# A change to a kernel

A Trainium2 kernel in raw Bass. Each change is traced through the code before it is run; then its result is given, and at the end why.

## The inputs

From the reference program:

~~~python
D_MODEL = 1024
BATCH = 1
SEQ = 256
DEPTH = 1
HEAD_DIM = 64
RET_W = 3 * D_MODEL // 8
RET_HEADS = RET_W // HEAD_DIM
HGRN_W = 3 * D_MODEL // 8
HGRN_HEADS = HGRN_W // HEAD_DIM
HGRN_DK = HEAD_DIM
GLA_W = D_MODEL // 4
GLA_HEADS = GLA_W // HEAD_DIM
GLA_DK = HEAD_DIM // 2
GLA_QK = GLA_HEADS * GLA_DK
GLA_GATE_RANK = 16
GLA_TAU = 16.0
D_MIX = RET_W + HGRN_W + GLA_W
CHUNK = 64
ROPE_BASE = 10000.0
EPS = 1e-6
F_MIN = 1e-30
N_GROUPS = 4
EXPERTS_PER_GROUP = 8
N_EXPERTS = N_GROUPS * EXPERTS_PER_GROUP
TOP_K_INNER = 2
D_EXPERT = D_MODEL // 4
N_MOD = 6
IN_PROJ_SIZES = (RET_W,) * 4 + (HGRN_W,) * 4 + (GLA_QK, GLA_QK, GLA_W, GLA_W, GLA_GATE_RANK)
IN_PROJ_DIM = sum(IN_PROJ_SIZES)
DEPTH_2 = 2
SSM_EXPAND = 2
SSM_D_INNER = SSM_EXPAND * D_MODEL
SSM_HEAD_DIM = 64
SSM_HEADS = SSM_D_INNER // SSM_HEAD_DIM
SSM_GROUPS = 4
SSM_STATE = 128
SSM_CONV = 4
SSM_CHUNK = 128
SSM_CONV_DIM = SSM_D_INNER + 2 * SSM_GROUPS * SSM_STATE
ATT_HEAD_DIM = 64
REL_BUCKETS = 32
def setup_inputs(seed=0):
    out = dict(first_inputs(seed))
    for name, value in second_inputs(seed + 1).items():
        if name != "x":
            out[name + "_2"] = value
    return out
def setup_inputs(seed=0):
    import zlib
    import numpy as np
    out = dict(_drawn_inputs(seed))
    spreads = {}
    factors = {'norm_mix': 4.782,
     'norm_ffn': 4.519,
     'ret_norm': 6.799,
     'hgrn_norm': 8.0,
     'gla_wa2': 3.099,
     'gla_ba': 6.058,
     'gla_norm': 8.0,
     'router_group_b': 8.0,
     'router_expert_b': 6.1,
     'norm_mix_g_2': 2.903,
     'norm_ffn_g_2': 3.069,
     'hy_conv_b_2': 8.0,
     'hy_d_skip_2': 32.8,
     'hy_ssm_norm_g_2': 4.72,
     'rel_table_2': 8.0,
     'cv_b_pw1_2': 8.0,
     'cv_b_dw_2': 8.0,
     'cv_ln_g_2': 5.306,
     'cv_ln_b_2': 31.939,
     'cv_b_pw2_2': 23.661}
    for name, (base, spread) in spreads.items():
        noise = np.random.default_rng([zlib.crc32(name.encode()), seed]).standard_normal(out[name].shape)
        drawn = base * np.exp(spread * noise) if base else spread * noise
        out[name] = jnp.asarray(drawn.astype(out[name].dtype))
    for name, factor in factors.items():
        out[name] = (out[name] * factor).astype(out[name].dtype)
    return out
~~~

## The kernel

This version passes the check below. Parts that the changes do not touch are left out, as marked.

~~~python
from contextlib import ExitStack
import concourse.bass as bass
from concourse import mybir
F32 = mybir.dt.float32
I32 = mybir.dt.int32
ALU = mybir.AluOpType
ACT = mybir.ActivationFunctionType
AX = mybir.AxisListType
ds = bass.ds
P = 128
D = 1024
S = 256
TT = S // P
KT = D // P
HD = 64
CW = 256
# ... lines 17 to 20 left out
EARLY = RING + EXTRA + 1 + MORE
EPS = 1e-6
F_MIN = 1e-30
RET_W, HGRN_W, GLA_W = 384, 384, 256
RET_H, HGRN_H, GLA_H, GLA_DK = 6, 6, 4, 32
# ... lines 26 to 28 left out
GROUPS, PER_GROUP, EXPERTS, SLOTS = 4, 8, 32, 32
LEVELS = 8
SSM_IN, SSM_H, SSM_G, STATE, CONV = 2048, 32, 4, 128, 4
XBC = SSM_IN + 2 * SSM_G * STATE
XT = XBC // P
ATT_G, KV_H, BUCKETS = 3, 16, 32
TAPS = 31
FFN_CHUNKS = 2816 // CW
# ... lines 37 to 39 left out
        self.sem, self.n = sem, 0
# ... lines 41 to 44 left out
def _program(nc, t, out, top):
    serial = [0]
    phase_sems = []
    def lasting_sem(name):
        return top.enter_context(nc.semaphore(name))
    def pool_dma_sem(name):
        serial[0] += 1
        return top.enter_context(nc.semaphore(f"{name}_{serial[0]}"))
    def sem(name):
        serial[0] += 1
        scope = ExitStack()
        s = scope.enter_context(nc.semaphore(f"{name}_{serial[0]}"))
        phase_sems.append((scope, s))
        return s
# ... lines 59 to 66 left out
        for scope, _ in reversed(old):
            scope.close()
    def sb(scope, name, shape, dt=F32, side=None):
        serial[0] += 1
        return scope.enter_context(nc.sbuf_tensor(f"{name}_{serial[0]}", shape, dt, side=side))
    def bc(ap, axis, n):
        v = ap.unsqueeze(axis)
        shape = list(v.shape)
        shape[axis] = n
        return v.broadcast_to(shape)
    ring = sb(top, "ring", [P, RING, 8 * CW])
    X = sb(top, "X", [P, TT, D])
    HT = sb(top, "HT", [P, KT, S])
    ident = sb(top, "ident", [P, P])
    ones = sb(top, "ones", [P, P])
    pairs = sb(top, "pairs", [P, 384])
    mod = sb(top, "mod", [P, 4, KT])
    gate_a = sb(top, "gate_a", [P, D])
    gate_b = sb(top, "gate_b", [P, D])
    mod_next = sb(top, "mod_next", [P, 2, KT])
    stat = sb(top, "stat", [P, 16])
    PS = top.enter_context(nc.psum_tensor("PS", [P, 8, 512], F32))
    landed = [lasting_sem(f"landed{i}") for i in range(EARLY)]
    used = lasting_sem("used")
    dve_step = Marks(lasting_sem("dve_step"))
    pool_step = Marks(lasting_sem("pool_step"))
    def stepper(eng, marks):
        def step(ins):
            marks.n += 1
            ins.then_inc(marks.sem, 1)
            eng.wait_ge(marks.sem, marks.n)
# ... lines 98 to 103 left out
    def kp(w, c0):
        return w.rearrange("(k p) n -> p k n", p=P)[:, :, ds(c0, CW)]
# ... lines 106 to 114 left out
    segs = {}
    def segment(name, sources):
        segs[name] = Segment(name, len(stream), len(sources))
        stream.extend(sources)
    def expert_order(n):
        order = [("g", 0), ("u", 0)]
# ... lines 121 to 139 left out
    segment("w_in", [pk(wi, c * CW) for c in WORDER])
    segment("w_out", [t["w_out"][0][kh * 512:(kh + 1) * 512, nh * 512:(nh + 1) * 512].rearrange("(k p) n -> p k n", p=P)
                      for kh in range(2) for nh in range(2)])
    def last_downs(half, pair):
        rows = t["expert_w_down"][0].rearrange("e (f p) n -> p (e f) n", p=P)
        return rows[:, ds(2 * (EXPERTS - QUAD + 2 * pair), 4), half * 512:(half + 1) * 512]
    segment("moe", [moe_source(k, QUAD * q + e) for q in range(QUADS) for k, e in QUAD_ORDER
                    if (q, k) != (QUADS - 1, "d")] + [last_downs(h, p) for h in range(2) for p in range(2)])
    XORDER = (8, 9, 10, 11, 0, 1, 2, 3, 4, 5, 6, 7)
    hy_out = t["hy_w_out"][0]
    segment("hy_x", [pk(hi, HY_X + c * CW) for c in XORDER])
    segment("hy_k", [pk(hi, HY_K + c * CW) for c in range(4)])
# ... lines 152 to 158 stand in the diff
    segment("ffn1", [ffn_source(1)(k, e) for k, e in expert_order(FFN_CHUNKS)])
    sent = [0]
    extra, more = [None], [None]
    def slot_of(n):
        j = n - segs["moe"].base
        if 0 <= j < QC * QUADS:
            place = j % EARLY
            return place if place >= RING else (segs["moe"].base + place) % RING
        return n % RING
    slots, before, turns, last_in = [], [], [], {}
    for n in range(len(stream)):
        slots.append(slot_of(n))
        before.append(last_in.get(slots[n]))
        turns.append(1 if before[n] is None else turns[before[n]] + 1)
        last_in[slots[n]] = n
    def slot_tile(n):
        if slots[n] == HT_PLACE:
# ... lines 176 to 179 left out
    def send(sp, source, n):
        if before[n] is not None:
            sp.wait_ge(used, before[n] + 1)
        shape = source.shape
        dst = slot_tile(n).rearrange("p (a b) -> p a b", b=shape[2])
        sp.dma_start(dst, source).then_inc(landed[slots[n]], 16)
# ... lines 186 to 195 left out
    def arrive(pe, n):
        pe.wait_ge(landed[slots[n]], 16 * turns[n])
    def w_slot(n, b=CW):
        return slot_tile(n).rearrange("p (a b) -> p a b", b=b)
    tok = lambda ap: ap.rearrange("(t p) n -> p t n", p=P)
    def carve(slab, at, shape):
        n = 1
        for d in shape:
            n *= d
        v = slab[:, at:at + n]
        names = "abcd"[:len(shape)]
        if len(shape) == 1:
            return v
        return v.rearrange("p (" + " ".join(names) + ") -> p " + " ".join(names),
                           **dict(zip(names[1:], shape[1:])))
# ... lines 211 to 220 left out
    with ExitStack() as scope:
# ... lines 222 to 230 left out
        w1 = carve(rope, 4 * RET_W, [3, S])
# ... lines 232 to 322 left out
        in_1, summed, rows_1, rows_ok, cols_1, cols_ok, in_2, summed_2, dec_in = (
# ... lines 324 to 327 left out
        evac, g_low, lowc, g_gate, y_ready, e_ready, ln_ready, a_ready = (
# ... lines 329 to 334 left out
        squared, meaned, rooted, inv, normed, gated = (sem("o_sq"), sem("o_mean"), sem("o_root"), sem("o_inv"),
# ... lines 336 to 338 left out
        def level_factors(eng, step, m, l, free=None):
            if free is not None:
                eng.wait_ge(gsc, free + l + 1)
# ... lines 342 to 352 left out
            if l < LEVELS:
                last = lambda h: half(a, h)[:, :, b - 1:b].broadcast_to([P, n, b])
                step(eng.tensor_tensor(half(u, 0), half(u, 0), last(1), ALU.mult))
                step(eng.tensor_tensor(half(a, 1), half(a, 1), last(0), ALU.mult))
        with nc.allow_non_contiguous_dma(reason="a few small vectors"), nc.Block() as block:
# ... lines 358 to 478 left out
            def _(pe):
# ... lines 480 to 533 left out
                def out_quarter(j):
# ... lines 535 to 537 left out
                    order = (3, 0, 1, 2) if part == 0 else (0, 1, 2, 3)
# ... lines 539 to 688 left out
            def _(act):
# ... lines 690 to 707 left out
                def evacuate(s):
                    act.wait_ge(used, s + 1)
                    bank = PS[:, s % 2, :]
# ... lines 711 to 780 left out
            def _(dve):
# ... lines 782 to 858 left out
                def rotate(i, part):
# ... lines 860 to 862 left out
                    if part == 0:
                        for a in range(2):
                            last = dve.tensor_tensor(c4[:, :, a, :], qk[:, :, a, :], bc(angle[:, 5, i, :], 1, 2 * RET_H), ALU.mult)
                        for a in range(2):
                            last = dve.tensor_tensor(s4[:, :, a, :], qk[:, :, a, :], bc(angle[:, 4, i, :], 1, 2 * RET_H), ALU.mult)
# ... lines 868 to 965 left out
                for g in range(4):
# ... lines 967 to 974 left out
                    xc = X[:, i, nh * 512:(nh + 1) * 512]
# ... lines 976 to 978 left out
    with ExitStack() as scope:
# ... lines 980 to 1001 left out
        ys, silu = carve(rows_work[:], 0, [D]), carve(rows_work[:], D, [CW])
# ... lines 1003 to 1012 left out
        x_turned, xt_dve, xt_act, wr_ok, made, squared, meaned, rooted, normed = (
# ... lines 1014 to 1029 left out
        base = segs["moe"].base
# ... lines 1031 to 1034 left out
        def item(q, kind, e):
# ... lines 1036 to 1038 left out
        with nc.Block() as block:
# ... lines 1040 to 1251 left out
            def _(dve):
# ... lines 1253 to 1260 left out
                dve.tensor_reduce(shift_sum[:], wr_t.rearrange("p k n -> p n k"), AX.X, ALU.add).then_inc(wr_ok, 1)
                dve.wait_ge(squared, TT)
                dve.tensor_scalar(stat[:, 2:4], stat[:, 0:2], 1.0 / D, EPS, ALU.mult, ALU.add).then_inc(meaned, 1)
                dve.wait_ge(rooted, 1)
                step(dve.reciprocal(stat[:, 6:8], stat[:, 4:6]))
                for i in range(TT):
                    dve.tensor_scalar(xn[:, i], X[:, i, :].rearrange("p (m k) -> p k m", k=KT), stat[:, 6 + i:7 + i], None, ALU.mult).then_inc(normed, 1)
# ... lines 1268 to 1275 left out
                dve.tensor_tensor(g4[:, 0], gl, bc(s1[:, 0, :], 2, GROUPS), ALU.subtract).then_inc(xin, 1)
# ... lines 1277 to 1282 left out
                for i in range(TT):
                    last = dve.tensor_tensor(em[:, i, :].rearrange("p (g e) -> p g e", g=GROUPS),
# ... lines 1285 to 1287 left out
                for i in range(TT):
                    last = dve.tensor_reduce(e8[:, 0, i, :], em[:, i, :].rearrange("p (g e) -> p e g", g=GROUPS),
# ... lines 1290 to 1296 left out
                dve.tensor_tensor(s1[:, 6, :], s1[:, 5, :], s1[:, 4, :], ALU.subtract).then_inc(xin, 1)
                first_of_equals(e8[:, 3], s1[:, 5, :], PER_GROUP, e8[:, 1], s1[:, 1, :], e8[:, 4])
                step(dve.tensor_tensor(e8[:, 1], e8[:, 2], e8[:, 4], ALU.add))
                for i in range(TT):
                    last = dve.tensor_tensor(member[:, i, :].rearrange("p (g e) -> p g e", g=GROUPS),
                                             bc(g4[:, 2, i, :], 2, PER_GROUP), bc(e8[:, 1, i, :], 1, GROUPS), ALU.mult)
                last.then_inc(ranked, 1)
# ... lines 1304 to 1314 left out
                for i in range(TT):
                    last = dve.tensor_tensor(em[:, i, :].rearrange("p (g e) -> p g e", g=GROUPS),
# ... lines 1317 to 1342 left out
                def make_rows(q):
                    for half in range(2):
                        dve.wait_ge(gathered, q * 2 + half + 1)
                        for k in range(4):
                            c = 4 * half + k
                            last = dve.tensor_scalar(hs[:, c, :], PS[:, half, k * P:(k + 1) * P], scale[:, c:c + 1],
                                                     shift[:, c:c + 1], ALU.mult, ALU.add)
                        last.then_inc(hs_ready, 1)
# ... lines 1351 to 1353 left out
                def gate_rows(q):
                    dve.wait_ge(used, item(q, "d", QUAD - 1) + 1)
# ... lines 1356 to 1377 left out
                for h in range(2):
                    dve.wait_ge(used, item(QUADS - 1, "d", 2 * h + 1) + 1)
                    part = slice(h * 512, (h + 1) * 512)
                    dve.tensor_tensor(ys[:, part], PS[:, 4 + h, :], gate_b[:, part], ALU.mult).then_inc(y_moved, 1)
# ... lines 1382 to 1388 left out
                with if_some(dve):
# ... lines 1390 to 1398 left out
                    with dve.Fori(0, EXPERTS) as e:
# ... lines 1400 to 1406 left out
                        dve.tensor_tensor(rest_gated, PS[:, 4:8, :].rearrange("p (i h) n -> p i (h n)", i=TT),
                                          bc(gate_b[:], 1, TT), ALU.mult).then_inc(weighted_out, 1)
                        dve.wait_ge(weighted_out, e + 1)
                        dve.tensor_tensor(X[:], X[:], rest_gated, ALU.add).then_inc(rest_added, 1)
# ... lines 1411 to 1424 left out
    with ExitStack() as scope:
        YT = sb(scope, "y_T", [P, 3 * KT, S])
        KTT = sb(scope, "att_k", [P, KT, S])
        V = sb(scope, "att_v", [P, TT, KV_H * HD])
        rows_q = sb(scope, "rows_q", [P, 4 * D])
        acc = carve(rows_q, 0, [2, 2 * D])
        QT = carve(rows_q, 0, [2, 2 * ATT_G, S])
        SM = carve(rows_q, 12 * S, [4, S])
        x_scores = sb(scope, "x_scores", [P, 2 * SSM_IN])
        xs = carve(x_scores, 0, [TT, SSM_IN])
        SC = carve(x_scores, 0, [4, ATT_G, S])
        PT = carve(x_scores, 12 * S, [2, 384])
        cbm = sb(scope, "cb_masked", [P, SSM_G, 384])
        dd = sb(scope, "decays", [P, 3, 384])
        W = sb(scope, "ssm_weights", [P, 4, 384])
        cum_bias = sb(scope, "cums_bias", [P, 12 * S])
        CB = carve(cum_bias, 0, [3, 4, S])
        BT = carve(cum_bias, 0, [4, ATT_G, S])
        stage = sb(scope, "ada_stage", [P, 2 * D])
        BC = sb(scope, "b_c", [P, 2 * SSM_G, S])
        rx_zb = sb(scope, "rx_zb", [P, 6 * (S + CONV - 1)])
        RX = carve(rx_zb, 0, [3, 2, S + CONV - 1])
# ... lines 1447 to 1453 stand in the diff
        dt_parts = sb(scope, "dt_parts", [P, S])
        quarter_sum = sb(scope, "quarter_sum", [P, SSM_H])
        convT = sb(scope, "conv_T", [P, (CONV + 1) * XT])
        gainT = sb(scope, "ssm_gain", [P, 2 * KT])
        dcol = sb(scope, "d_skip", [P, 2 * KT])
# ... lines 1459 to 1505 left out
        x_squared, x_out = sem("g_xsquared"), sem("o_xout")
# ... lines 1507 to 1510 left out
        base = segs["hy_x"].base
        NX, K0, V0, Q0, Z0, NP = 12, 12, 16, 20, 32, 40
# ... lines 1513 to 1516 left out
        ATT_SLOTS = KV_H // 2 * TT
# ... lines 1518 to 1521 left out
        for j in range(3):
            att_at[(35 + j // 2, 2 * j % 4)] = ATT_SLOTS + j
        add_at = {(s, 3): s - 2 for s in range(2, 18)}
        QUARTERS = [(s, q) for s in range(NP + 1) for q in range(4)]
        (evac, made, moved1, e_in, e_out, la_ok, conv, conv_tap, silud, xturned, xready) = (
# ... lines 1527 to 1531 left out
        cum_out, cum_in = pool_dma_sem("cum_out"), [pool_dma_sem(f"cum_in{j}") for j in range(3)]
        bias_in = [pool_dma_sem("bias_in0"), pool_dma_sem("bias_in1")]
        scored, biased, maxed, probs, added, scaled, turned, copied, valued, moved_att = (
            sem("a_scored"), sem("a_biased"), sem("a_maxed"), sem("a_exped"), sem("a_added"), sem("a_scaled"),
            sem("a_turned"), sem("a_copied"), sem("a_valued"), sem("a_moved"))
        dt_moved = sem("h_dt_moved")
# ... lines 1538 to 1544 stand in the diff
        row_sums, row_copies = sem("d_rowsum"), sem("d_rowcopy")
        ADDS = 2 * KT
        wv = t["ada_w"][0].rearrange("(p k) (g n) -> p k g n", k=KT, n=2 * D)
        def q_tile(h, g, i):
            r0, m = HD * (h % 2), h // 2
            return QT[r0:r0 + HD, (m // 2) % 2, 2 * g + m % 2, i * P:(i + 1) * P]
        def conv_tiles(s):
            tile = 2 * XORDER[s]
            return YT[:, tile:tile + 2, :] if s >= 4 else BC[:, tile - 2 * KT:tile - 2 * KT + 2, :]
        with nc.Block() as block:
            @block.sync
            def _(sp):
                send_until(sp, base)
                fetched_n = 0
                for s in range(NP + 12):
                    for (step_no, _), a in add_at.items():
                        if step_no == s + (s > 0) or (s == 0 and step_no <= 1):
                            if a:
                                sp.wait_ge(summed, a)
# ... lines 1564 to 1569 left out
            def _(pe):
# ... lines 1571 to 1643 left out
                def score(k):
                    m, i = k // TT, k % TT
                    n = (i + 1) * P
                    if m % 2 == 0 and i == 0:
                        pe.wait_ge(evac, Q0 + 3 * (m // 2) + 3)
# ... lines 1649 to 1658 left out
                def turn(k):
                    pe.wait_ge(scaled, 2 * k + 2)
                    if k == 0:
                        pe.wait_ge(xready, SSM_IN // CW)
                    else:
                        pe.wait_ge(copied, 2 * k)
# ... lines 1665 to 1669 left out
                def value(m):
                    pe.wait_ge(copied, 4 * m + 4)
                    if m:
                        pe.wait_ge(moved_att, m)
# ... lines 1674 to 1690 left out
                def turn_rows():
# ... lines 1692 to 1694 left out
                    mm.then_inc(cols, 1)
# ... lines 1696 to 1703 left out
                for s, q in QUARTERS:
                    if s == NP:
                        break
                    if q == 0:
                        arrive(pe, base + s)
                        if s >= 2:
                            pe.wait_ge(evac, s - 1)
                    mm = quarter(s, q)
                    if q == 3:
                        mm.then_inc(used, 1)
# ... lines 1714 to 1725 left out
                    if (s, q) == (19, 2):
                        pe.wait_ge(summed, ADDS)
# ... lines 1728 to 1731 left out
                    if (s, q) == (19, 3):
                        pe.wait_ge(xready, SSM_IN // CW)
# ... lines 1734 to 1736 left out
                    if (s, q) in att_at:
                        k = att_at[s, q]
                        if 2 <= k < ATT_SLOTS + 2:
                            turn(k - 2)
                        if k < ATT_SLOTS:
# ... lines 1742 to 1786 stand in the diff
                def evacuate(s):
                    act.wait_ge(used, base + s + 1)
                    rows = PS[:, s % 2, :].rearrange("p (a b) -> p a b", a=2)
                    if s < NX:
                        if s >= 3:
                            act.wait_ge(conv, s - 2)
                        ins = act.activation(RX[:, s % 3, :, CONV - 1:], rows, ACT.Copy)
                    elif s < V0:
                        j = s - K0
                        ins = act.activation(KTT[:, 2 * j:2 * j + 2, :], rows, ACT.Copy)
                    elif s < Q0:
                        j = s - V0
                        ins = act.activation(V[:, :, j * CW:(j + 1) * CW], rows, ACT.Copy)
                    elif s < Z0:
                        c, g = (s - Q0) // 3, (s - Q0) % 3
                        if c == 0 and g == 0:
                            act.wait_ge(cols, 1)
# ... lines 1804 to 1812 left out
                    ins.then_inc(evac, 1)
                def move_att(m):
                    act.wait_ge(valued, m + 1)
                    act.activation(YT[:, 2 * KT + m, :], PS[:, 7, 0:S], ACT.Copy).then_inc(moved_att, 1)
                def square(j):
                    act.wait_ge(gated_y, j + 1)
                    if j >= 2:
                        act.wait_ge(sq_added, j - 1)
# ... lines 1821 to 1823 left out
                for i in range(TT):
                    act.activation(xn[:, i, :], X[:, i, :], ACT.Square, accum_out=stat[:, i:i + 1]).then_inc(n_squared, 1)
                act.wait_ge(n_meaned, 1)
                act.activation(stat[:, 12:16], stat[:, 8:12], ACT.Sqrt).then_inc(n_rooted, 1)
# ... lines 1828 to 1831 left out
                for s, q in QUARTERS:
# ... lines 1833 to 1848 left out
                    if (s, q) == (6, 1):
                        act.wait_ge(cum_ps, 1)
                        act.activation(cumT[:], PS[0:SSM_H, 7, 0:S], ACT.Copy).then_inc(cum_mv, 1)
                    if (s, q) in att_at:
                        k = att_at[s, q]
                        if 2 <= k < ATT_SLOTS + 2:
# ... lines 1855 to 1859 left out
                            for hd in range(2):
                                for st in range(i + 1):
                                    ins = act.activation(PT[:, hd, S * st + P * (i - st):S * st + P * (i - st) + P],
                                                         PS[:, 6, hd * S + st * P:hd * S + (st + 1) * P][:, ::-1], ACT.Copy)
                                ins.then_inc(copied, 1)
                        if k < ATT_SLOTS:
                            n = (k % TT + 1) * P
                            for hd in range(2):
                                u = 2 * k + hd
                                act.wait_ge(maxed, u + 1)
                                act.activation(SC[:, u % 4, :, 0:n], SC[:, u % 4, :, 0:n], ACT.Exp,
                                               bias=nmax[:, u % 4:u % 4 + 1], accum_out=zsum[:, u % 4:u % 4 + 1])\
                                    .then_inc(probs, 1)
                        if k >= 4 and k % 2 == 0:
                            move_att((k - 4) // 2)
                    if q == 3 and Z0 + 1 <= s <= NP:
# ... lines 1876 to 1898 stand in the diff
                    dve.tensor_copy(convT[:], PS[:, 7, 0:(CONV + 1) * XT])
                    dve.tensor_copy(gainT[:], PS[:, 7, P:P + 2 * KT])
                    dve.wait_ge(made, 3)
                    step(dve.tensor_tensor(dt[:], PS[:, 5, S:S + TT * SSM_H].rearrange("p (i h) -> p i h", i=TT),
                                           bc(rowc[:, 0, :], 1, TT), ALU.add))
# ... lines 1904 to 1908 left out
                    for hd in range(2):
                        half = slice(hd * HD, (hd + 1) * HD)
# ... lines 1911 to 1929 left out
                def convolve(s):
                    dve.wait_ge(evac, s + 1)
# ... lines 1932 to 1947 left out
                    dve.sem_inc(conv, 1)
# ... lines 1949 to 1959 left out
                def add(a):
# ... lines 1961 to 1964 left out
                    if k == 0:
                        dve.tensor_scalar(acc[:, j, :], stage[:], cv[:, 0:1], None, ALU.mult).then_inc(summed, 1)
                    else:
                        dve.wait_ge(summed, a - 1)
                        dve.scalar_tensor_tensor(out=acc[:, j, :], in0=stage[:], scalar=cv[:, k:k + 1], in1=acc[:, j, :],
                                                 op0=ALU.mult, op1=ALU.add).then_inc(summed, 1)
                dve.wait_ge(fg_in, 16)
                for i in range(TT):
                    dve.tensor_tensor(xg[:, i, :], X[:, i, :], gate_a[:], ALU.mult).then_inc(n_gained, 1)
                for i in range(TT):
                    dve.wait_ge(n_gained, i + 1)
                    dve.scalar_tensor_tensor(out=squares[:, i, :], in0=xg[:, i, :], scalar=1.0, in1=xg[:, i, :], op0=ALU.mult,
                                             op1=ALU.mult, accum_out=stat[:, 2 + i:3 + i]).then_inc(x_squared, 1)
# ... lines 1978 to 1988 left out
                for i in range(TT):
                    dve.tensor_scalar(xn[:, i, :], xg[:, i, :], stat[:, i:i + 1], None, ALU.mult).then_inc(n_scaled, 1)
# ... lines 1991 to 1996 left out
                for s, q in QUARTERS:
# ... lines 1998 to 2015 left out
                    if (s, q) in ssd_at:
                        h = ssd_at[s, q]
                        if h < SSM_H:
# ... lines 2019 to 2023 left out
                            dve.tensor_scalar(dd[:, h % 3, S:384], c[:, P:S], cums[:, 1, h:h + 1], 0.0,
                                              ALU.subtract, ALU.min).then_inc(diffed, 1)
# ... lines 2026 to 2037 left out
                    if (s, q) == (20, 1):
# ... lines 2039 to 2041 left out
                        dve.wait_ge(cols, 1)
# ... lines 2043 to 2049 left out
                    if (s, q) in att_at:
# ... lines 2051 to 2069 left out
                        if 1 <= k <= ATT_SLOTS:
                            n = ((k - 1) % TT + 1) * P
                            for hd in range(2):
                                u = 2 * (k - 1) + hd
                                dve.wait_ge(added, u + 1)
# ... lines 2075 to 2104 stand in the diff
                def load_bias(m):
                    if m >= 2:
                        pool.wait_ge(biased, 4 * (m - 1))
                    for hd in range(2):
                        h = 2 * m + hd
# ... lines 2110 to 2124 left out
                pool.dma_start(gate_a[:], t["ada_b"][0][2 * D:3 * D].partition_broadcast(P)).then_inc(late, 16)
                for s, q in QUARTERS:
# ... lines 2127 to 2160 left out
                    if q == 3 and Z0 + 1 <= s <= NP:
                        j = s - Z0 - 1
                        pool.wait_ge(squared, j + 1)
                        if j == 0:
                            pool.tensor_copy(sq_sum, SQ[:, 0, :]).then_inc(sq_added, 1)
                        else:
                            pool.wait_ge(sq_added, j)
                            pool.tensor_tensor(sq_sum, sq_sum, SQ[:, j % 2, :], ALU.add).then_inc(sq_added, 1)
                        for m in range(2 * j, 2 * j + 2):
                            ins = pool.tensor_scalar(YT[:, m, :], YT[:, m, :], gainT[:, m:m + 1], None, ALU.mult)
                        ins.then_inc(gained, 1)
# ... lines 2172 to 2201 left out
    tmp = sb(tail, "gated", [P, 2, 512])
# ... lines 2203 to 2226 left out
    squared, meaned, rooted, scaled, turned, left, right = (
# ... lines 2228 to 2242 left out
    P1, P2, P5, P3, P6, P4, P7, TURN = (PS[:, b // 2, b % 2 * CW:(b % 2 + 1) * CW] for b in range(8))
# ... lines 2244 to 2258 left out
    order = expert_order(FFN_CHUNKS)
# ... lines 2260 to 2272 left out
    with nc.Block() as block:
        @block.sync
        def _(sp):
            def ffn(f, source):
                assert sent[0] == FFN_BASE[f] + RING
                with sp.Fori(0, PAIRS - 1) as i:
                    for j in range(6):
                        idx = RING + j
                        kind, e = order[idx]
                        sp.wait_ge(used, FFN_BASE[f] + idx - RING + 1 + i * 6)
# ... lines 2283 to 2285 left out
                        sp.dma_start(dst, src).then_inc(landed[n % RING], 16)
# ... lines 2287 to 2289 left out
            for at, m in enumerate(PE_TILES):
                send_until(sp, B_PW1 + m + 1)
                sp.wait_ge(glued, m + 1)
                sp.dma_start(up_dram[at], UP[:, m, :]).then_inc(up_out, 16)
# ... lines 2294 to 2309 left out
        def _(pe):
# ... lines 2311 to 2353 left out
            def product(dst, lhs, rhs):
                for k in range(KT // 2):
                    mm = pe.matmul(dst, lhs[k], rhs[k], start=(k == 0), stop=(k == KT // 2 - 1))
                return mm
# ... lines 2358 to 2371 left out
            def seven(f, e):
# ... lines 2373 to 2375 left out
                rows = lambda h, i: [HT[:, 4 * h + k, i * P:(i + 1) * P] for k in range(4)]
# ... lines 2377 to 2618 left out
        def _(dve):
# ... lines 2620 to 2645 left out
            def sum_rows_of_x(norm):
                dve.wait_ge(left, 4 * (norm + 1))
                dve.wait_ge(right, 4 * (norm + 1))
                a11, a12, a21, a22 = (HT[:, 4 * h:4 * h + 4, i * P:(i + 1) * P] for i in range(TT) for h in range(2))
# ... lines 2650 to 2653 left out
            def sum_weights(f, e):
# ... lines 2655 to 2657 left out
                t1, t2, t4 = (wsum[:, e % 2, j] for j in range(3))
# ... lines 2659 to 2803 left out
            for c in range(4):
# ... lines 2805 to 2811 left out
                xc = X[:, :, c * CW:(c + 1) * CW]
# ... lines 2813 to 2880 left out
def _constants(np):
# ... lines 2882 to 2903 left out
    order = np.tile(16.0 - np.arange(16), (P, 1))
    out = {"ident": np.eye(P), "pairs": pairs, "levels": levels, "decay": decay, "freq": np.tile(freq, (P, 1)),
           "onehot": onehot, "gmask": gmask, "gsel": gsel, "order": order,
           "slots": np.tile(np.arange(SLOTS), (P, 1)), "headmean": np.kron(np.eye(2), np.full((HD, HD), 1.0 / HD))}
# ... lines 2908 to 2936 left out
~~~

## The check

Each version is built for the chip and then run in the instruction-level simulator with its race detector on. The run must end, and the outputs must be finite and agree with the reference within bounds. A version can fail by a data race, a semaphore race, a deadlock, NaN or inf, wrong values, a read of memory that it has not written, or a refusal by the build. The simulator fills memory that was never written with NaN and refuses most reads of bytes that still belong to an earlier tile. The race detector takes semaphore waits and drains, with what follows from them, as order. Queue order serves between TensorE's matmuls and transposes, except in the row-tile case below; on another engine it does not order a compute instruction's write after an earlier compute instruction's read, whatever the distance. It also counts as data races, when nothing orders them, two engines on one PSUM bank and 32-partition quadrant, reads included; two matmuls from different row tiles of one tiling mode into one bank and quadrant; and two Pool instructions in which different Q7 cores both read or both write the same 16 partitions, the cores being counted from each operand's start partition. A wait on an engine's compute instruction covers its earlier compute instructions. Most reads of SBUF or PSUM bytes last written under another tensor's name are refused, padding included.

## Change 1, to the kernel above

~~~diff
--- before.py
+++ after.py
@@ -152,7 +152,9 @@
     segment("hy_v", [pk(hi, HY_V + c * CW) for c in range(4)])
     segment("hy_q", [pk(hi, HY_Q + (g * 4 + c) * CW) for c in range(4) for g in range(ATT_G)])
     segment("hy_z", [pk(hi, HY_Z + c * CW) for c in range(8)])
-    segment("hy_out", [kp(hy_out[g * D:(g + 1) * D, :], c * CW) for c in range(4) for g in (2, 0, 1)])
+    OUT_GROUPS = (2, 0, 1)
+    segment("hy_out", [kp(hy_out[g * D:(g + 1) * D, :], (2 * pc + h) * CW) for pc in range(2)
+                       for g, h in ((2, 0), (2, 1), (0, 0), (1, 0), (0, 1), (1, 1))])
     segment("ffn0", [ffn_source(0)(k, e) for k, e in expert_order(FFN_CHUNKS)])
     segment("pw1", [pk(t["cv_w_pw1"][0], h * D + c * CW) for c in range(4) for h in range(2)])
     segment("pw2", [kp(t["cv_w_pw2"][0], c * CW) for c in range(4)])
@@ -1447,7 +1449,13 @@
         zb = carve(rx_zb, 0, [3, 2, S])
         SQ = dd[:].rearrange("p a b -> p (a b)")[:, 0:4 * S].rearrange("p (a n) -> p a n", a=2)
         sq_sum = cbm[:].rearrange("p a b -> p (a b)")[:, 0:2 * S]
-        ta = W[:].rearrange("p a b -> p (a b)")[:, 0:2 * 512].rearrange("p (a n) -> p a n", a=2)
+        ta = W[:].rearrange("p a b -> p (a b)")[:, 0:4 * CW].rearrange("p (i n) -> p i n", i=TT)
+        partial = rx_zb[:, 0:6 * CW].rearrange("p (a n) -> p a n", a=6)
+        out_sum0 = sb(scope, "out_sums", [P, 3, 4, CW])
+        out_sum = (out_sum0[:], carve(rows_q, 0, [3, 4, CW]), carve(x_scores, 0, [3, 4, CW]))
+        y_sum = (KTT[:].rearrange("p a s -> p (a s)").rearrange("p (j k n) -> p j k n", j=4, k=4),
+                 V[:].rearrange("p i n -> p (i n)").rearrange("p (j k n) -> p j k n", j=4, k=4),
+                 carve(cum_bias, 0, [4, 4, P]))
         rows_next = stage[:, 2 * 512:3 * 512]
         tmp = stage[:, 0:2 * 512].rearrange("p (a n) -> p a n", a=2)
         wdt = sb(scope, "w_dt", [P, KT, SSM_H])
@@ -1538,7 +1546,27 @@
         gated_y, squared, sq_added, gained, msum, meaned, rooted = (
             sem("y_gated"), sem("y_squared"), sem("y_added"), sem("y_gained"), sem("y_msum"), sem("y_meaned"),
             sem("y_rooted"))
-        part_a, summed_out = sem("o_part"), sem("o_out")
+        part_a, out_products, out_summed, y_summed = sem("o_part"), sem("o_products"), sem("o_wsum"), sem("o_ysum")
+        read_a, read_b = sem("o_read_a"), sem("o_read_b")
+        OUT = segs["hy_out"].base
+        SEVEN = ("P2", "P1", "P6", "P5", "P3", "P7", "P4")
+        OUT_ORDER = {(0, 0): SEVEN, (0, 1): ("P2", "P1", "P3", "P7", "P5", "P6", "P4"), (1, 0): SEVEN, (1, 1): SEVEN}
+        HOMES = ({"P2": (2, 0), "P1": (2, 1), "P6": (3, 0), "P5": (3, 1), "P3": (4, 0), "P7": (4, 1), "P4": (5, 0)},
+                 {"P2": (6, 0), "P1": (6, 1), "P6": (7, 0), "P5": (7, 1), "P3": (0, 0), "P7": (0, 1), "P4": (1, 0)})
+        OUT_PIECES = ((0, 0), (0, 1), (1, 1), (1, 0))
+        def out_home(part, name):
+            bank, at = HOMES[part][name]
+            return PS[:, bank, at * CW:(at + 1) * CW]
+        def out_done(pc, part, name):
+            return 14 * pc + 7 * part + OUT_ORDER[pc, part].index(name) + 1
+        def out_bank_done(pc, part, name):
+            bank = HOMES[part][name][0]
+            return max(out_done(pc, part, other) for other in SEVEN if HOMES[part][other][0] == bank)
+        def out_items(n):
+            pc, gi = n // 3, n % 3
+            return tuple(OUT + 6 * pc + at for at in ((0, 1), (2, 4), (3, 5))[gi])
+        def y_block(g, i, h):
+            return YT[:, g * KT + 4 * h:g * KT + 4 * h + 4, i * P:(i + 1) * P]
         cv_ok, fetched, summed, cols, cols_ok, rows_a, rows_b, gate_ok = (
             sem("d_c"), pool_dma_sem("d_fetched"), sem("d_summed"), sem("d_cols"),
             sem("d_colsok"), sem("d_rows_a"), sem("d_rows_b"), sem("d_gates"))
@@ -1742,45 +1770,53 @@
                             score(k)
                         if k >= 3 and k % 2 == 0:
                             value((k - 3) // 2)
-                def out_half(n, g, i, bank, start, stop):
-                    w = w_slot(n)
-                    for k in range(KT):
-                        mm = pe.matmul(PS[:, bank, i * CW:(i + 1) * CW], YT[:, g * KT + k, i * P:(i + 1) * P], w[:, k, :],
-                                       start=start and k == 0, stop=stop and k == KT - 1)
-                    return mm
-                for c in range(4):
-                    n = base + NP + 3 * c
-                    arrive(pe, n)
-                    if c == 0:
-                        pe.wait_ge(moved_att, KT)
-                        pe.wait_ge(evac, NP - 1)
-                    elif c == 1:
-                        pe.wait_ge(evac, NP)
-                    else:
-                        pe.wait_ge(part_a, c - 1)
-                    for i in range(TT):
-                        mm = out_half(n, 2, i, c % 2, True, True)
-                    mm.then_inc(used, 1)
-                    if c == 0:
-                        pe.wait_ge(copied, 2 * ATT_SLOTS)
-                    if c >= 2:
-                        pe.wait_ge(summed_out, c - 1)
-                    if c == 0:
-                        pe.wait_ge(gained, 8)
-                    for i in range(TT):
-                        for g in range(2):
-                            if i == 0:
-                                arrive(pe, n + 1 + g)
-                            mm = out_half(n + 1 + g, g, i, 6 + c % 2, g == 0, g == 1)
-                            if i == TT - 1:
+                def out_half(pc, part):
+                    order = OUT_ORDER[pc, part]
+                    sets = [3 * pc + gi for gi in ((0,), (1, 2))[part]]
+                    operands = {name: [] for name in order}
+                    for n in sets:
+                        g, ys, ws = OUT_GROUPS[n % 3], y_sum[n % 3], out_sum[n % 3]
+                        w0, w1 = (w_slot(item) for item in out_items(n))
+                        for name, lhs, rhs in (("P2", y_block(g, 0, 1), w0[:, 4:8, :]), ("P1", y_block(g, 0, 0), w0[:, 0:4, :]),
+                                               ("P6", ys[:, 1], ws[:, 1]), ("P5", ys[:, 0], ws[:, 0]),
+                                               ("P3", ys[:, 3], w1[:, 4:8, :]), ("P7", ys[:, 2], w1[:, 0:4, :]),
+                                               ("P4", y_block(g, 1, 1), ws[:, 2])):
+                            operands[name] += [(lhs[:, k, :], rhs[:, k, :]) for k in range(4)]
+                    summed = [name for name in order if name not in ("P2", "P1", "P3")][0]
+                    free = order[max(order.index("P3"), order.index("P7")) + 1]
+                    for n in sets:
+                        arrive(pe, out_items(n)[0])
+                    pe.wait_ge(y_summed, sets[-1] % 3 + 1)
+                    for name in order:
+                        if name == "P3":
+                            for n in sets:
+                                arrive(pe, out_items(n)[1])
+                        if name == summed:
+                            pe.wait_ge(out_summed, sets[-1] + 1)
+                        if (pc, part, name) == (0, 1, "P4"):
+                            pe.wait_ge(meaned, 1)
+                        pairs_in = operands[name]
+                        for j, (lhs, rhs) in enumerate(pairs_in):
+                            mm = pe.matmul(out_home(part, name), lhs, rhs, start=(j == 0), stop=(j == len(pairs_in) - 1))
+                            if name in (summed, free) and j < len(sets):
                                 mm.then_inc(used, 1)
-                    if c == 0:
-                        pe.wait_ge(sq_added, 8)
-                        for i in range(TT):
-                            for a in range(2):
-                                mm = pe.matmul(PS[:, 2, i:i + 1], sq_sum[:, a * S + i * P:a * S + (i + 1) * P], ones[:, 0:1],
-                                               start=(a == 0), stop=(a == 1))
-                        mm.then_inc(msum, 1)
+                        mm.then_inc(out_products, 1)
+                pe.wait_ge(moved_att, KT)
+                pe.wait_ge(copied, 2 * ATT_SLOTS)
+                out_half(0, 0)
+                pe.wait_ge(evac, NP)
+                pe.wait_ge(sq_added, 8)
+                for i in range(TT):
+                    for a in range(2):
+                        mm = pe.matmul(PS[:, 1, S + i:S + i + 1], sq_sum[:, a * S + i * P:a * S + (i + 1) * P], ones[:, 0:1],
+                                       start=(a == 0), stop=(a == 1))
+                mm.then_inc(msum, 1)
+                out_half(0, 1)
+                pe.wait_ge(read_a, 1)
+                out_half(1, 0)
+                pe.wait_ge(read_b, 1)
+                out_half(1, 1)
+                pe.wait_ge(read_a, 2)
                 keep_clock(pe, 3, 6)
             @block.scalar
             def _(act):
@@ -1876,23 +1912,89 @@
                         square(s - Z0 - 1)
                 act.wait_ge(meaned, 1)
                 act.activation(stat[:, 4:6], stat[:, 2:4], ACT.Sqrt).then_inc(rooted, 1)
-                def square_x(c):
-                    act.wait_ge(x_out, c + 1)
-                    for i in range(TT):
-                        act.activation(HT[:, 2 * c + i, :], X[:, i, c * CW:(c + 1) * CW], ACT.Square,
-                                       accum_out=stat[:, 8 + 4 * i + c:9 + 4 * i + c])
-                for c in range(4):
-                    act.wait_ge(used, base + NP + 3 * c + 1)
-                    if c >= 2:
-                        act.wait_ge(summed_out, c - 1)
-                    act.activation(ta[:, c % 2, :], PS[:, c % 2, :], ACT.Copy).then_inc(part_a, 1)
-                    if c >= 2:
-                        square_x(c - 2)
-                square_x(2)
-                square_x(3)
+                def square_x(pc, at):
+                    i, c = OUT_PIECES[at][0], 2 * pc + OUT_PIECES[at][1]
+                    act.wait_ge(x_out, 4 * pc + at + 1)
+                    act.activation(HT[:, 2 * c + i, :], X[:, i, c * CW:(c + 1) * CW], ACT.Square,
+                                   accum_out=stat[:, 8 + 4 * i + c:9 + 4 * i + c])
+                for pc in range(2):
+                    for part in range(2):
+                        act.wait_ge(out_products, out_done(pc, part, "P1"))
+                        if pc:
+                            act.wait_ge((read_a, read_b)[part], pc)
+                        act.activation(partial[:, part, :], out_home(part, "P1"), ACT.Copy).then_inc(part_a, 1)
+                    for at in range(4):
+                        square_x(pc, at)
             @block.vector
             def _(dve):
                 step = stepper(dve, dve_step)
+                def sum_y(gi):
+                    if gi:
+                        dve.wait_ge(gained, 4 * gi)
+                    g, ys = OUT_GROUPS[gi], y_sum[gi]
+                    a11, a12, a21, a22 = (y_block(g, i, h) for i in range(TT) for h in range(2))
+                    step(dve.tensor_tensor(ys[:, 0], a21, a22, ALU.add))
+                    step(dve.tensor_tensor(ys[:, 2], a11, a21, ALU.subtract))
+                    step(dve.tensor_tensor(ys[:, 1], ys[:, 0], a11, ALU.subtract))
+                    dve.tensor_tensor(ys[:, 3], a12, ys[:, 1], ALU.subtract).then_inc(y_summed, 1)
+                def sum_out(n):
+                    for item in out_items(n):
+                        dve.wait_ge(landed[slots[item]], 16 * turns[item])
+                    if n >= 3:
+                        dve.wait_ge(out_products, out_done(0, min(n % 3, 1), "P4"))
+                    w0, w1 = (w_slot(item) for item in out_items(n))
+                    t1, t2, t4 = (out_sum[n % 3][:, j] for j in range(3))
+                    step(dve.tensor_tensor(t1, w1[:, 0:4, :], w0[:, 0:4, :], ALU.subtract))
+                    step(dve.tensor_tensor(t2, w1[:, 4:8, :], t1, ALU.subtract))
+                    step(dve.tensor_tensor(w1[:, 0:4, :], w1[:, 4:8, :], w1[:, 0:4, :], ALU.subtract))
+                    dve.tensor_tensor(t4, w0[:, 4:8, :], t2, ALU.subtract).then_inc(out_summed, 1)
+                def out_terms(pc, part):
+                    def product(name):
+                        dve.wait_ge(out_products, out_bank_done(pc, part, name))
+                        return out_home(part, name)
+                    p1, u, w, v = partial[:, part, :], partial[:, 2, :], partial[:, 3, :], partial[:, 4, :]
+                    return product, p1, u, w, v
+                def combine_a(pc):
+                    product, p1, u, w, v = out_terms(pc, 0)
+                    dve.wait_ge(part_a, 2 * pc + 1)
+                    cols = slice(2 * pc * CW, (2 * pc + 2) * CW)
+                    dve.tensor_tensor(ta[:, 0, 0:CW], product("P2"), p1, ALU.add)
+                    step(dve.tensor_tensor(u, product("P6"), p1, ALU.add))
+                    step(dve.tensor_tensor(w, product("P5"), u, ALU.add))
+                    dve.tensor_tensor(ta[:, 0, CW:], product("P3"), w, ALU.add)
+                    step(dve.tensor_tensor(v, product("P7"), u, ALU.add))
+                    dve.tensor_tensor(ta[:, 1, CW:], product("P5"), v, ALU.add)
+                    ins = dve.tensor_tensor(ta[:, 1, 0:CW], product("P4"), v, ALU.add)
+                    step(ins)
+                    dve.sem_inc(read_a, 1)
+                    for i in range(TT):
+                        last = dve.tensor_tensor(ta[:, i, :], ta[:, i, :], gate_a[:, cols], ALU.mult)
+                    step(last)
+                    for i in range(TT):
+                        last = dve.tensor_tensor(X[:, i, cols], X[:, i, cols], ta[:, i, :], ALU.add)
+                    step(last)
+                def combine_b(pc):
+                    product, p1, u, w, v = out_terms(pc, 1)
+                    def finish(at, rows):
+                        i, c = OUT_PIECES[at][0], 2 * pc + OUT_PIECES[at][1]
+                        xc = X[:, i, c * CW:(c + 1) * CW]
+                        step(dve.scalar_tensor_tensor(out=rows, in0=rows, scalar=stat[:, 6 + i:7 + i],
+                                                      in1=gate_a[:, c * CW:(c + 1) * CW], op0=ALU.mult, op1=ALU.mult))
+                        dve.tensor_tensor(xc, xc, rows, ALU.add).then_inc(x_out, 1)
+                    dve.wait_ge(part_a, 2 * pc + 2)
+                    rows = [ta[:, i, h * CW:(h + 1) * CW] for i, h in OUT_PIECES]
+                    step(dve.tensor_tensor(rows[0], product("P2"), p1, ALU.add))
+                    step(dve.tensor_tensor(u, product("P6"), p1, ALU.add))
+                    finish(0, rows[0])
+                    step(dve.tensor_tensor(w, product("P5"), u, ALU.add))
+                    step(dve.tensor_tensor(rows[1], product("P3"), w, ALU.add))
+                    finish(1, rows[1])
+                    step(dve.tensor_tensor(v, product("P7"), u, ALU.add))
+                    step(dve.tensor_tensor(rows[2], product("P5"), v, ALU.add))
+                    finish(2, rows[2])
+                    step(dve.tensor_tensor(rows[3], product("P4"), v, ALU.add))
+                    dve.sem_inc(read_b, 1)
+                    finish(3, rows[3])
                 def setup():
                     dve.wait_ge(made, 1)
                     dve.tensor_copy(dt_parts[:], PS[:, 5, 0:S]).then_inc(dt_moved, 1)
@@ -2075,30 +2177,33 @@
                                 step(dve.reciprocal(zinv[:, u % 4:u % 4 + 1], zsum[:, u % 4:u % 4 + 1]))
                                 dve.tensor_scalar(SM[:, u % 4, 0:n], SM[:, u % 4, 0:n], zinv[:, u % 4:u % 4 + 1], None,
                                                   ALU.mult).then_inc(scaled, 1)
+                    if (s, q) == (37, 2):
+                        dve.wait_ge(moved_att, KT)
+                        sum_y(0)
+                    if (s, q) == (37, 3):
+                        sum_out(0)
+                    if (s, q) == (38, 2):
+                        sum_y(1)
                     if q == 1 and Z0 + 1 <= s <= NP:
                         j = s - Z0 - 1
                         dve.wait_ge(evac, s)
                         part = YT[:, 2 * j:2 * j + 2, :]
                         dve.tensor_tensor(part, part, zb[:, j % 3], ALU.mult).then_inc(gated_y, 1)
+                sum_y(2)
+                sum_out(1)
+                sum_out(2)
                 dve.wait_ge(msum, 1)
-                dve.tensor_scalar(stat[:, 2:4], PS[:, 2, 0:TT], 1.0 / SSM_IN, EPS, ALU.mult, ALU.add).then_inc(meaned, 1)
+                dve.tensor_scalar(stat[:, 2:4], PS[:, 1, S:S + TT], 1.0 / SSM_IN, EPS, ALU.mult, ALU.add).then_inc(meaned, 1)
                 dve.wait_ge(rooted, 1)
                 step(dve.reciprocal(stat[:, 6:8], stat[:, 4:6]))
                 dve.wait_ge(gate_ok, 2)
-                for c in range(4):
-                    dve.wait_ge(used, base + NP + 3 * c + 3)
-                    dve.wait_ge(part_a, c + 1)
-                    for i in range(TT):
-                        ins = dve.scalar_tensor_tensor(out=tmp[:, c % 2, i * CW:(i + 1) * CW],
-                                                       in0=PS[:, 6 + c % 2, i * CW:(i + 1) * CW],
-                                                       scalar=stat[:, 6 + i:7 + i], in1=ta[:, c % 2, i * CW:(i + 1) * CW],
-                                                       op0=ALU.mult, op1=ALU.add)
-                    ins.then_inc(summed_out, 1)
-                    dve.wait_ge(summed_out, c + 1)
-                    part = tmp[:, c % 2, :].rearrange("p (i n) -> p i n", i=TT)
-                    step(dve.tensor_tensor(part, part, bc(gate_a[:, c * CW:(c + 1) * CW], 1, TT), ALU.mult))
-                    xc = X[:, :, c * CW:(c + 1) * CW]
-                    dve.tensor_tensor(xc, xc, part, ALU.add).then_inc(x_out, 1)
+                combine_a(0)
+                sum_out(3)
+                combine_b(0)
+                sum_out(4)
+                sum_out(5)
+                combine_a(1)
+                combine_b(1)
             @block.gpsimd
             def _(pool):
                 step = stepper(pool, pool_step)
~~~

### Trace

1. Hunks in order.
   - `hy_out` becomes, per column pair `pc`, six items: (2,0),(2,1),(0,0),(1,0),(0,1),(1,1).
   - Buffers: `ta` is re-viewed on `W`, and `partial` lies on `rx_zb`. `out_sum0` is a new `sb` of [P,3,4,256]. `out_sum` also uses `rows_q` and `x_scores`; `y_sum` uses `KTT`, `V` and `cum_bias`.
   - Semaphores: `summed_out` goes; `out_products`, `out_summed`, `y_summed`, `read_a` and `read_b` come.
   - PE: `out_half` runs seven products per half in banks 2-5 or 6, 7, 0, 1; `msum` moves to bank 1, columns 256-257.
   - ACT: copies P1 to `partial` and squares X by pieces.
   - DVE: `sum_y`, `sum_out`, `combine_a`, `combine_b`.

2. Algebra. `ys` holds S1=a21+a22, S2=S1-a11, S3=a11-a21 and S4=a12-S2. The weights hold T1=b12-b11, T2=b22-T1, T3=b22-b12 (in place in `w1[:, 0:4]`) and t4=b21-T2. The products are P1=a11b11, P2=a12b21, P3=S4b22, P4=a22t4, P5=S1T1, P6=S2T2, P7=S3T3. Then C11=P1+P2, u=P1+P6, C12=u+P5+P3, C22=u+P7+P5 and C21=u+P7+P4. `OUT_PIECES` (0,0),(0,1),(1,1),(1,0) matches the row order in `combine_b`. Part 0 is unscaled attention and part 1 is scaled by `stat[:, 6+i]`, as the removed code had it.

3. Counts of `used`. Part (0,0): one at P6 (item 0), one at P4 (item 1). Part (0,1): `summed`=P7 gives two (items 2, 3), `free`=P5 gives two (items 4, 5). That is six per pair and twelve in all, in stream order. Can a slot be refilled while DVE still reads it? `pe.wait_ge(out_summed, sets[-1] + 1)` stands before the first of these increments, so it cannot.

4. `out_products`: 7 per half, `out_done` = 14·pc+7·part+index+1, last 28. The `used` and `out_products` increments land on different matmuls (j=0,1 against j=3 or 7). TensorE completes matmuls in program order, so each count covers its predecessors.

5. PSUM banks.
   - Is ACT's read of P1 alone in bank 2? P2 precedes P1, and DVE waits `part_a` before touching the bank.
   - For shared banks 3, 4, 7, 0, DVE waits `out_bank_done`, the later of the two products.
   - Bank 1: `msum` is read by DVE while P4 of (0,1) goes there; `pe.wait_ge(meaned, 1)` closes it.
   - Reuse in pc=1 waits `read_a`/`read_b`, each raised after a `step` on the last PSUM read.
   - The first use of banks 2-7 waits `copied` 32 and `moved_att` 8; banks 0/1 wait `evac` 40.

6. Aliases. `KTT` and `V` are overwritten after `moved_att` 8, which follows the last value product. `rows_q` 0..3071 is exactly `QT`; `x_scores` 0..3071 is exactly `SC`; DVE has waited `added` for every score. `partial[:, 0]` lies on `zb[0]`; ACT has waited `gated_y` 8 in `square`. `YT` groups 0/1 reach PE through `y_summed` 3, behind `gained` 8. All of these are views of the same tensors, so no name changes.

7. DVE hazards. `sum_out` puts a `step` between dependent operations. The unstepped last X add of `finish(3)` reads `ta[1, 0:CW]`; `combine_a(1)` rewrites it only after steps inside `sum_out(4)`. Nothing is left open there.

8. Deadlock. `sum_out(1)` needs items 2, 4 and `sum_out(2)` needs 3, 5, while `used` for item 2 needs `out_summed` 3. Four items must therefore be resident at once. The definition of `RING` is left out. The FFN sender's loop advances six items per trip (`+ i * 6`) onto a fixed `landed[n % RING]`, so `RING` should divide 6. With 3, item 5 would wait for item 2 and never arrive. With 6, item 45 of the phase waits only for item 39, and the chain runs to the end.

9. Space, since `out_sum0` adds 3·4·256·4 = 12288 bytes per partition.
   - Lasting tensors without the ring: 8192 (X) + 8192 (HT) + 512 + 512 + 1536 + 128 + 4096 + 4096 + 64 + 64 = 27392.
   - Printed tensors of this phase before the change: YT 24576, KTT 8192, V 8192, `rows_q` 16384, `x_scores` 16384, `cbm` 6144, `dd` 4608, W 6144, `cum_bias` 12288, `stage` 8192, BC 8192, `rx_zb` 6216, `dt_parts` 1024, `quarter_sum` 128, `convT` 480, `gainT` 64, `dcol` 64, `wdt` 1024. The sum is 128296.
   - Ring at 6: 6·8192 = 49152.
   - Before: 204840 plus unprinted small tensors.
   - After: 217128 plus the same.

10. The Trainium skill's SBUF page gives 224 KiB active per partition, about 208 KiB usable once the descriptor scratch is taken: 212992 bytes. The kernel issues Pool DMAs, which use that scratch. Before the change 8152 bytes remained for unprinted tensors, which fits. After it, the printed tensors alone pass the limit by 4136 bytes. Does some scope close to make room? All of these are live at once, and `out_sum0` is opened in the phase's `ExitStack` beside its other tensors. The one unprinted quantity is `RING`, inferred in step 8.

11. Weighing. Synchronization, banks, aliases and algebra close. The riskiest new access, the in-place T3 write into a ring slot, is closed by the `out_summed` wait. The 12 KiB allocation is the weak point: with a ring of six it exceeds the usable partition and would be refused at the build, before anything runs. With a ring of three the step 8 cycle would hang instead. A builder with a smaller scratch reservation would let the version pass. The forecast is a build refusal for space, with real doubt because `RING` is not printed.

Verdict before the run: the build refuses it (chance of passing: 45 in 100).

### Result

The version passed the check. It also gave the right result on a Trainium2 chip.

## Why change 1 passed

A near version failed with a data race:

~~~text
PsumBankConflict: PSUM bank conflict (core 0): DVE READ(PS) and the earlier PE WRITE(PS) both use PSUM bank 0, partitions 0-31, and nothing orders them: the earlier instruction is PE instruction #2553 and engine DVE is only synchronized with PE instructions through #2545.
Prior Instruction I-5430 :  PE Matmult out=[dt.float32@PS_set+256:[[4096, 128], [1, 256]]] in=[dt.float32@x_scores_183_set+2816:[[4096, 128], [1, 256]], dt.float32@y_T_179_set+3968:[[6144, 128], [1, 128]]] start_tensor_calc=False stop_tensor_calc=True tile_size=(128, 128) tile_position=(0, 0)  update:S[o_products_270]++1
[cut]
~~~

From that version to this one:

~~~diff
--- before.py
+++ after.py
@@ -1553,5 +1553,5 @@
         OUT_ORDER = {(0, 0): SEVEN, (0, 1): ("P2", "P1", "P3", "P7", "P5", "P6", "P4"), (1, 0): SEVEN, (1, 1): SEVEN}
         HOMES = ({"P2": (2, 0), "P1": (2, 1), "P6": (3, 0), "P5": (3, 1), "P3": (4, 0), "P7": (4, 1), "P4": (5, 0)},
-                 {"P2": (6, 0), "P1": (6, 1), "P6": (7, 0), "P5": (7, 1), "P3": (0, 0), "P4": (0, 1), "P7": (1, 0)})
+                 {"P2": (6, 0), "P1": (6, 1), "P6": (7, 0), "P5": (7, 1), "P3": (0, 0), "P7": (0, 1), "P4": (1, 0)})
         OUT_PIECES = ((0, 0), (0, 1), (1, 1), (1, 0))
         def out_home(part, name):
@@ -1560,4 +1560,7 @@
         def out_done(pc, part, name):
             return 14 * pc + 7 * part + OUT_ORDER[pc, part].index(name) + 1
+        def out_bank_done(pc, part, name):
+            bank = HOMES[part][name][0]
+            return max(out_done(pc, part, other) for other in SEVEN if HOMES[part][other][0] == bank)
         def out_items(n):
             pc, gi = n // 3, n % 3
@@ -1791,5 +1794,5 @@
                         if name == summed:
                             pe.wait_ge(out_summed, sets[-1] + 1)
-                        if (pc, part, name) == (0, 1, "P7"):
+                        if (pc, part, name) == (0, 1, "P4"):
                             pe.wait_ge(meaned, 1)
                         pairs_in = operands[name]
@@ -1948,5 +1951,5 @@
                 def out_terms(pc, part):
                     def product(name):
-                        dve.wait_ge(out_products, out_done(pc, part, name))
+                        dve.wait_ge(out_products, out_bank_done(pc, part, name))
                         return out_home(part, name)
                     p1, u, w, v = partial[:, part, :], partial[:, 2, :], partial[:, 3, :], partial[:, 4, :]
~~~

The easiest place to break is bank sharing: `HOMES` puts two products in one 2 KiB bank, and PE may still write the second while DVE reads the first. `product` closes it with `dve.wait_ge(out_products, out_bank_done(pc, part, name))`, the later of the two counts.

The near version waited only `out_done` and homed P3 and P4 of part 1 in bank 0. The message's write is P4's last matmul: `PS_set+256`, `x_scores` at 2816 (t4, k=3) and `y_T` at 3968 (group 1, last tile, second token half). DVE is synchronized through #2545, eight matmuls earlier, which is one whole two-set product. In the (0,1) order those eight are P4's own and #2545 is the last matmul of P6, so the read is P3 of pc 0, after `product("P6")`. In the (1,1) order a P3 wait would leave sixteen.

The new `HOMES` pairs P3 with P7, and P7 precedes P6 in the (0,1) order, so that pair is gone there. The bank wait is still needed: in (1,1), P3's own count leaves P7 unfinished (not run).

The rule is bank × 32-partition quadrant, not address. The message and the Trainium skill's PSUM page agree; that page measures PE-write against VectorE-read collisions as real on trn2.

The trace in hindsight. Steps 10 and 11 went wrong. The sums of step 9 recount correctly: 27392 + 128296 + 49152 = 204840, and 217128 with `out_sum0`. Step 10 then took the SBUF page's "≈208 KiB usable", 212992 bytes, as the builder's hard limit, although that figure is approximate and the page's active size is 224 KiB, 229376 bytes, which leaves 12248 over the printed tensors.

Step 8's own reasoning makes `RING` 6: it must divide the `i * 6` stride, and four items of `hy_out` must be resident together. With 6, the build accepted more than 212992 bytes, so the page's usable figure was not the limit here. No printed line sets the builder's limit, so space should have stayed an open doubt and not the verdict. Step 10 was also wrong to call `RING` the one unprinted quantity: step 9 itself leaves unprinted small tensors out of its sums.

Step 8's ring-of-three hang does not apply to the passing version. Step 5 was sound: it named `out_bank_done` for the shared banks and `meaned` for bank 1. Step 11 should have called that the riskiest access instead of the T3 write.

To carry over. When two matmul products share a PSUM bank and quadrant, check that a reader of either waits for the later write there, or that PE waits for the read before that write, in every issue order used. Do not turn an approximate usable-SBUF figure into a certain build refusal when the total is under the active size and no printed line sets the scratch reservation.
